# A change to a kernel

A Trainium2 kernel in Tile for eight cores. Each change is traced through the code before it is run; then its result is given, and at the end why.

## The inputs

From the reference program:

~~~python
D_MODEL = 1024
BATCH = 1
SEQ = 1024
DEPTH = 1
CHUNK = 64
D_MIX = D_MODEL
GDN_HEADS = 4
GDN_HEAD_DIM = 128
GDN_WIDTH = GDN_HEADS * GDN_HEAD_DIM
SC_WIDTH = D_MIX - GDN_WIDTH
SC_GROUPS = 8
GDN_CONV = 4
SC_CONV = 3
D_FF = -(-8 * D_MODEL // (3 * 256)) * 256
RMS_EPS = 1e-6
L2_EPS = 1e-6
Q_OFF = 0
K_OFF = GDN_WIDTH
V_OFF = 2 * GDN_WIDTH
Z_OFF = 3 * GDN_WIDTH
A_OFF = 4 * GDN_WIDTH
BETA_OFF = A_OFF + GDN_HEADS
SCB_OFF = BETA_OFF + GDN_HEADS
SCC_OFF = SCB_OFF + SC_WIDTH
SCH_OFF = SCC_OFF + SC_WIDTH
D_IN = SCH_OFF + SC_WIDTH
kernel_name = "hybrid_gdn_shortconv_adaln_block"
_drawn_inputs = setup_float32
def setup_float32(seed: int = 0) -> dict:
    key = jax.random.key(0)
    ks = jax.random.split(key, 20)
    f32 = jnp.float32
    nrm = lambda k, shape, scale: jax.random.normal(k, shape, f32) * scale
    dt = jnp.exp(jax.random.uniform(ks[8], (DEPTH, GDN_HEADS), f32, math.log(1e-3), math.log(1e-1)))
    return {
        "x": nrm(ks[0], (BATCH, SEQ, D_MODEL), 1.0),
        "c": nrm(ks[1], (BATCH, D_MODEL), 1.0),
        "w_ada": nrm(ks[2], (DEPTH, D_MODEL, 6 * D_MODEL), 0.5 * D_MODEL ** -0.5),
        "b_ada": nrm(ks[3], (DEPTH, 6 * D_MODEL), 0.02),
        "norm1_w": 1.0 + nrm(ks[4], (DEPTH, D_MODEL), 0.02),
        "w_in": nrm(ks[5], (DEPTH, D_MODEL, D_IN), D_MODEL ** -0.5),
        "conv_qkv_w": nrm(ks[6], (DEPTH, GDN_CONV, 3 * GDN_WIDTH), GDN_CONV ** -0.5),
        "A_log": jnp.log(jax.random.uniform(ks[7], (DEPTH, GDN_HEADS), f32, 1.0, 16.0)),
        "dt_bias": dt + jnp.log(-jnp.expm1(-dt)),
        "gdn_norm_w": 1.0 + nrm(ks[9], (DEPTH, GDN_HEAD_DIM), 0.02),
        "conv_short_w": nrm(ks[10], (DEPTH, SC_CONV, SC_WIDTH), SC_CONV ** -0.5),
        "w_out": nrm(ks[11], (DEPTH, D_MIX, D_MODEL), D_MIX ** -0.5),
        "norm2_w": 1.0 + nrm(ks[12], (DEPTH, D_MODEL), 0.02),
        "w_gate": nrm(ks[13], (DEPTH, D_MODEL, D_FF), D_MODEL ** -0.5),
        "w_up": nrm(ks[14], (DEPTH, D_MODEL, D_FF), D_MODEL ** -0.5),
        "w_down": nrm(ks[15], (DEPTH, D_FF, D_MODEL), D_FF ** -0.5),
        "norm_f_w": 1.0 + nrm(ks[16], (D_MODEL,), 0.02),
    }
def setup_float32(seed=0):
    import zlib
    import numpy as np
    out = dict(_drawn_inputs(seed))
    spreads = {}
    factors = {'norm1_w': 5.691, 'gdn_norm_w': 64.0, 'norm2_w': 53.549, 'norm_f_w': 8.744}
    for name, (base, spread) in spreads.items():
        noise = np.random.default_rng([zlib.crc32(name.encode()), seed]).standard_normal(out[name].shape)
        drawn = base * np.exp(spread * noise) if base else spread * noise
        out[name] = __import__('jax').numpy.asarray(drawn.astype(out[name].dtype))
    for name, factor in factors.items():
        out[name] = (out[name] * factor).astype(out[name].dtype)
    return out
def setup_inputs():
    return {k: jnp.asarray(v).astype(jnp.bfloat16) for k, v in setup_float32(0).items()}
~~~

## The kernel

This version passes the check below.

~~~python
import contextlib
import numpy as np
import ml_dtypes
import concourse.bass as bass
from concourse import mybir
from concourse.replica_groups import get_cc_xor_peer_info
ACT = mybir.ActivationFunctionType
ALU = mybir.AluOpType
AX = mybir.AxisListType
BF = mybir.dt.bfloat16
F32 = mybir.dt.float32
P = 128
LEVELS = (1, 2, 4, 8, 16, 32, 64)
def input_shard_spec():
    eight = ("core_a", "core_b", "hbm")
    return {"w_ada": (None, eight, None), "c": (None, eight),
            "w_gate": (None, None, "hbm"), "w_up": (None, None, "hbm"), "w_down": (None, "hbm", None)}
def _constants():
    i = np.arange(P)
    r, c = i[:, None], i[None, :]
    upper = (r <= c).astype(np.float32)
    mats = [
        (r == c).astype(np.float32),
        upper,
        -upper,
        np.where(c >= r, 0.0, -1e30),
        np.where(r > c, 0.0, -1e30),
    ]
    for s in LEVELS:
        same = (r // (2 * s)) == (c // (2 * s))
        mats.append((same & (r % (2 * s) >= s) & (c % (2 * s) < s)).astype(np.float32))
    return np.concatenate(mats, axis=1).astype(ml_dtypes.bfloat16)
def kernel(tc, ins, outs):
    E_ = mybir.EngineType
    with tc.manual_schedule(engines={E_.PE, E_.Activation, E_.DVE, E_.Pool, E_.SP}):
        _body(tc, ins, outs)
def _body(tc, ins, outs):
    nc = tc.nc
    V, S, G, T = nc.vector, nc.scalar, nc.gpsimd, nc.tensor
    groups = [list(range(8))]
    with tc.sbuf_pool(name="sb", bufs=1) as sb, tc.sbuf_pool(name="wst", bufs=1) as wst, \
            tc.psum_pool(name="ps", bufs=1) as pp:
        def ps(shape, dt=F32):
            return pp.tile(shape, dt, name="g", tag="g", bufs=4)
        def bank(tag, shape, dt=F32):
            return pp.tile(shape, dt, name=tag, tag=tag, bufs=1)
        bulk = []
        def dep(d, prev):
            tc.add_manual_dep(
                d.ins, prev.ins.name,
                mybir.DependencyInfo(mybir.DependencyClass.Sync, mybir.DependencyReason.DATA),
                reason="bounded DMA queue",
            )
        def load(out, in_, depth=3):
            d = nc.sync.dma_start(out=out, in_=in_)
            if len(bulk) >= depth:
                dep(d, bulk[-depth])
            bulk.append(d)
            return d
        const_np = _constants()
        ncm = const_np.shape[1]
        cdram = nc.inline_tensor(const_np, name="cmats")
        cm = sb.tile([P, ncm], BF, name="cm")
        wa = sb.tile([P, 2048], BF, name="wa", tag="oall")
        ccol = sb.tile([P, 1], BF, name="ccol")
        nc.sync.dma_start(out=ccol[:], in_=ins["c"][0, :].rearrange("(p o) -> p o", o=1))
        nc.sync.dma_start(out=wa[:], in_=ins["w_ada"][0, :, 0:2048])
        S.dma_start(out=cm[:, 0:P], in_=cdram[:, 0:P])
        row = lambda ap: ap.rearrange("(r f) -> r f", f=P)
        parc = sb.tile([48, P], BF, name="parc")
        G.dma_start(out=parc[:], in_=row(ins["conv_qkv_w"][0].rearrange("j n -> (j n)")))
        par = sb.tile([P, P], BF, name="par")
        V.memset(par[:], 0.0)
        S.dma_start(out=par[0:48, :], in_=row(ins["b_ada"][0]))
        G.dma_start(out=par[48:56, :], in_=row(ins["norm1_w"][0]))
        S.preload_act_table_set("natural_log_exp_and_others")
        pid = nc.sync.partition_id()
        xt = sb.tile([P, 1024], BF, name="xt")
        nc.sync.dma_start(out=xt[:], in_=ins["x"][0, bass.ds(pid * P, P), :])
        xh = sb.tile([4, 1024], BF, name="xh")
        nc.sync.dma_start(out=xh[:], in_=ins["x"][0, bass.ds(((pid + 7) & 7) * P + 124, 4), :])
        parb = sb.tile([P, P], BF, name="parb")
        V.memset(parb[:], 0.0)
        G.dma_start(out=parb[56:64, :], in_=row(ins["norm2_w"][0]))
        G.dma_start(out=parb[112:124, :], in_=row(ins["conv_short_w"][0].rearrange("j n -> (j n)")))
        G.dma_start(out=parb[124:125, :], in_=ins["gdn_norm_w"][0:1, :])
        dta = sb.tile([P, 8], BF, name="dta")
        G.dma_start(out=dta[:, 0:4], in_=ins["dt_bias"][0:1, :].to_broadcast([P, 4]))
        G.dma_start(out=dta[:, 4:8], in_=ins["A_log"][0:1, :].to_broadcast([P, 4]))
        mask_dram = nc.inline_tensor(
            np.array([[0.0]] + [[1.0]] * 7, dtype=np.float32), name="hmask")
        hm = sb.tile([P, 1], F32, name="hm")
        win = ins["w_in"][0].rearrange("(k p) n -> p k n", p=P)
        wab = sb.tile([P, 8, 8], BF, name="wab")
        def wtile():
            return wst.tile([P, 8, 512], BF, name="win", tag="win", bufs=9)
        def load_win(c0, depth=3):
            t = wtile()
            load(t[:, 0:4, :], win[:, 0:4, c0:c0 + 512], depth)
            load(t[:, 4:8, :], win[:, 4:8, c0:c0 + 512], depth)
            return t
        ones = sb.tile([P, P], BF, name="ones")
        V.memset(ones[:], 1.0)
        nones = sb.tile([P, P], BF, name="nones")
        V.memset(nones[:], -1.0)
        o128 = sb.tile([P, P], BF, name="o128")
        V.memset(o128[:], 1.0 / 128)
        o1024 = sb.tile([P, P], BF, name="o1024")
        V.memset(o1024[:], 1.0 / 1024)
        ceps = sb.tile([P, P], BF, name="ceps")
        V.memset(ceps[:], 2.0 ** -13)
        eps6 = sb.tile([P, 1], F32, name="eps6")
        V.memset(eps6[:], 1e-6)
        epsq = sb.tile([P, 1], F32, name="epsq")
        V.memset(epsq[:], 128e-12)
        mhalf = sb.tile([P, 4], F32, name="mhalf")
        V.memset(mhalf[:], -0.5)
        Q = sb.tile([P, 6, 2, 2, P], BF, name="Q", tag="big6")
        V.memset(Q[:], 0.0)
        Sl = sb.tile([P, 8, 64], BF, name="Sl")
        V.memset(Sl[:, 0, :], 0.0)
        def bc_h(m, n=4):
            return m.unsqueeze(1).to_broadcast([P, n, P])
        dump = bank("q1", [P, 4, P])
        def warm(n, dump=dump):
            for _ in range(n):
                T.matmul(dump[:], ones[:], bc_h(nones[:]), start=True, stop=True, skip_group_check=True)
        warm(7)
        ident = cm[:, 0:P]
        Um = cm[:, P:2 * P]
        nU = cm[:, 2 * P:3 * P]
        maskT = cm[:, 3 * P:4 * P]
        maskS = cm[:, 4 * P:5 * P]
        lvl = {s: cm[:, (5 + i) * P:(6 + i) * P] for i, s in enumerate(LEVELS)}
        ce = sb.tile([P, 1], F32, name="ce")
        S.activation(ce[:], ccol[:], ACT.Exp, scale=-1.0)
        V.tensor_scalar(ce[:], ce[:], 1.0, None, ALU.add)
        V.reciprocal(ce[:], ce[:])
        cact = sb.tile([P, 1], BF, name="cact")
        V.tensor_tensor(cact[:], ccol[:], ce[:], ALU.mult)
        al1 = sb.tile([P, 8, 16], F32, name="al1")
        al2 = sb.tile([P, 8, 32], F32, name="al2")
        rx = sb.tile([P, 8, 192], BF, name="rx")
        Sx = sb.tile([P, 8, 64], BF, name="Sx")
        stack = contextlib.ExitStack()
        cc = stack.enter_context(tc.collective(
            replica_groups=groups, shared_outs=[al1[:], al2[:], rx[:], Sx[:]], sems=4))
        def ada_send(pa, n, al, sem):
            st = sb.tile([P, n], F32, name=f"ms{n}")
            cp = V.tensor_copy(st[:], pa[:])
            inc = cc.remote_dma_broadcast_einops(al[:], st[:], remote_sem=cc.sems[sem], repeat="R p f -> S p R f")
            return cp, inc
        def a2a(dst, src, sem):
            inc = cc.remote_dma_broadcast_einops(dst, src, remote_sem=cc.sems[sem], rearrange="R P S F -> S P R F")
            cc.wait_inc(cc.sems[sem], inc, acquire=[dst])
        pc_ = ps([P, 48], BF)
        T.transpose(pc_[:], parc[:], cm[0:48, 0:48])
        tap = sb.tile([P, 48], F32, name="tap")
        V.tensor_scalar(tap[:], pc_[:], 0.5, None, ALU.mult)
        dgq = sb.tile([P, 3, 16, P], BF, name="dgq", tag="big12")
        dgs = sb.tile([P, 12, P], BF, name="dgs")
        def diag(gi, j, i, eng=V):
            c = j * 12 + gi * 4 + i
            if eng is S:
                S.activation(dgq[:, gi, j * 4 + i, :], ident, ACT.Copy, scale=tap[:, c:c + 1])
            else:
                eng.tensor_scalar(dgq[:, gi, j * 4 + i, :], ident, tap[:, c:c + 1], None, ALU.mult)
        for i in range(4):
            diag(1, 0, i)
        for i in range(2):
            diag(1, 1, i, S)
        diag(1, 3, 0, G)
        pa1 = ps([P, 16])
        for j in range(16):
            T.matmul(pa1[:, j:j + 1], wa[:, j * P:(j + 1) * P], cact[:], start=True, stop=True)
        cp1, inc1 = ada_send(pa1, 16, al1, 0)
        pp_ = ps([P, P], BF)
        T.transpose(pp_[:], par[:], ident)
        parT = sb.tile([P, P], F32, name="parT")
        S.activation(parT[:], pp_[:], ACT.Copy)
        w_k = wtile()
        for k in (0, 2, 4, 6):
            d = nc.sync.dma_start(out=w_k[:, k:k + 2, :], in_=win[:, k:k + 2, 512:1024])
            if k == 2:
                nc.sync.dma_start(out=hm[:], in_=mask_dram[bass.ds(pid, 1), :].to_broadcast([P, 1]))
                nc.sync.dma_start(out=wab[:], in_=win[:, :, 2048:2056])
            if k > 2:
                dep(d, cp1)
                bulk.append(d)
        load(cm[:, P:ncm], cdram[:, P:ncm])
        w_v = load_win(1024)
        w_q = load_win(0)
        w_z = load_win(1536)
        w_sc = load_win(2056 + 512)
        w_sh = load_win(2056 + 1024, 2)
        wa2 = wtile()[:].rearrange("p k n -> p (k n)")
        for hf in range(2):
            load(wa2[:, 2048 * hf:2048 * hf + 2048], ins["w_ada"][0, :, 2048 + 2048 * hf:4096 + 2048 * hf], 2)
        w_sb = load_win(2056, 2)
        nf = sb.tile([P, 1024], BF, name="nf")
        wo = [wtile(), wtile()]
        woutv = ins["w_out"][0].rearrange("(k p) n -> p k n", p=P)
        def load_wo(kh, after):
            for hf in range(2):
                d = load(wo[hf][:, 4 * kh:4 * kh + 4, :], woutv[:, 4 * kh:4 * kh + 4, hf * 512:(hf + 1) * 512], 2)
                if hf == 0:
                    dep(d, after)
        scr = sb.tile([P, 1024], BF, name="scr")
        ssx = sb.tile([P, 4], F32, name="ssx")
        scrh = sb.tile([4, 1024], BF, name="scrh")
        rsx = sb.tile([P, 2], F32, name="rsx")
        for i, (src, dst, n) in enumerate(((xt, scr, P), (xh, scrh, 4))):
            V.scalar_tensor_tensor(dst[:, 0:512], src[:, 0:512], 1.0, src[:, 0:512], ALU.mult, ALU.mult,
                                   accum_out=ssx[0:n, 2 * i:2 * i + 1])
            S.activation(dst[:, 512:1024], src[:, 512:1024], ACT.Square, accum_out=ssx[0:n, 2 * i + 1:2 * i + 2])
        for i in range(2, 4):
            diag(1, 1, i, S)
        for i in range(1, 4):
            diag(1, 3, i, G)
        xn = sb.tile([P, 1024], BF, name="xn", tag="n2")
        for i, n in ((0, P), (1, 4)):
            r = rsx[0:n, i:i + 1]
            V.tensor_scalar(r, ssx[0:n, 2 * i + 1:2 * i + 2], 1.0 / 1024, 1e-6, ALU.mult, ALU.add)
            S.activation(r, ssx[0:n, 2 * i:2 * i + 1], ACT.Ln, scale=1.0 / 1024, bias=r)
            S.activation(r, r, ACT.Exp, scale=-0.5)
        cc.wait_inc(cc.sems[0], inc1, acquire=[al1[:]])
        mod1 = sb.tile([P, 16], F32, name="mod1")
        V.tensor_reduce(out=mod1[:], in_=al1[:].rearrange("p r f -> p f r"), op=ALU.add, axis=AX.X)
        V.tensor_scalar(xn[:, 0:640], xt[:, 0:640], rsx[:, 0:1], None, ALU.mult)
        S.activation(xn[:, 640:1024], xt[:, 640:1024], ACT.Copy, scale=rsx[:, 0:1])
        V.tensor_tensor(mod1[:], mod1[:], parT[:, 0:16], ALU.add)
        G1 = sb.tile([P, 8], F32, name="G1")
        V.scalar_tensor_tensor(G1[:], mod1[:, 8:16], 1.0, parT[:, 48:56], ALU.add, ALU.mult)
        nea = sb.tile([P, 4], F32, name="nea")
        S.activation(nea[:], dta[:, 4:8], ACT.Exp)
        V.tensor_scalar(xh[:], xh[:], rsx[0:4, 1:2], hm[0:4, :], ALU.mult, ALU.mult)
        warm(1)
        shm = sb.tile([P, 8], F32, name="shm")
        V.tensor_scalar(shm[:], mod1[:, 0:8], hm[:], None, ALU.mult)
        warm(3)
        pt = [ps([P, 4, P], BF) for _ in range(2)]
        for k in range(8):
            T.transpose(pt[k // 4][:, k % 4, :], xn[:, k * P:(k + 1) * P], ident)
        pth = ps([P, 8, 4], BF)
        for k in range(8):
            T.transpose(pth[:, k, :], xh[:, k * P:(k + 1) * P], cm[0:4, 0:4])
        warm(3)
        for j in range(4):
            for i in range(4):
                diag(2, j, i, G)
        pb_ = bank("i1", [P, P], BF)
        T.transpose(pb_[:], parb[:], ident)
        parB = sb.tile([P, P], F32, name="parB")
        hT = sb.tile([P, 8, 132], BF, name="hT")
        hh_ = sb.tile([P, 8, 4], F32, name="hh_")
        def hmain(k):
            if k < 4 or k == 7:
                V.tensor_scalar(hT[:, k, 4:132], pt[k // 4][:, k % 4, :], G1[:, k:k + 1], mod1[:, k:k + 1], ALU.mult, ALU.add)
            else:
                S.activation(hT[:, k, 4:132], pt[1][:, k - 4, :], ACT.Identity, scale=G1[:, k:k + 1], bias=mod1[:, k:k + 1])
        for k in (0, 4, 1, 5, 2, 6):
            hmain(k)
        V.tensor_tensor(hh_[:], pth[:], G1[:].unsqueeze(2).to_broadcast([P, 8, 4]), ALU.mult)
        hmain(3)
        V.tensor_tensor(hT[:, :, 0:4], hh_[:], shm[:].unsqueeze(2).to_broadcast([P, 8, 4]), ALU.add)
        hmain(7)
        for i in range(4):
            diag(1, 2, i)
        xT = sb.tile([P, 8, P], BF, name="xT")
        S.activation(parB[:], pb_[:], ACT.Copy)
        KO = (0, 4, 1, 5, 2, 6, 3, 7)
        def run(gen):
            for _ in gen:
                pass
        def g_mm(dst, w, i, halo):
            for n, k in enumerate(KO):
                T.matmul(dst, w[:, k, i * P:(i + 1) * P], hT[:, k, 0 if halo else 4:132], start=n == 0, stop=n == 7)
                if n == 3:
                    yield
        def g_proj_halo(w, o, e0=S, e1=V):
            for pr in range(2):
                t = ps([P, 2, 132])
                for i in range(2):
                    yield from g_mm(t[:, i, :], w, 2 * pr + i, True)
                    if i == 0:
                        yield
                if (e0, e1)[pr] is S:
                    S.activation(o[:, 2 * pr:2 * pr + 2, :], t[:], ACT.Copy)
                else:
                    V.tensor_copy(o[:, 2 * pr:2 * pr + 2, :], t[:])
                yield
        def g_proj_plain(w, t):
            for i in range(4):
                yield from g_mm(t[:, i, :], w, i, False)
                yield
        def conv_mm(t, psb, gi, i, ti):
            for j in range(4):
                T.matmul(t[:, ti, :], dgq[:, gi, j * 4 + i, :], psb[:, i, 1 + j:129 + j], start=j == 0, stop=j == 3)
        tht = [sb.tile([P, 4, P], F32, name=f"tht{i}") for i in range(2)]
        nth = [0]
        def silu2(o, t, n, scale):
            th = tht[nth[0] % 2]
            nth[0] += 1
            S.activation(th[:, 0:n, :], t, ACT.Tanh, scale=scale)
            V.scalar_tensor_tensor(o, th[:, 0:n, :], 1.0, t, ALU.add, ALU.mult)
        def g_conv_silu(psb, gi, o):
            for g in range(2):
                t = ps([P, 2, P])
                for i in range(2):
                    conv_mm(t, psb, gi, 2 * g + i, i)
                    yield
                silu2(o[:, 2 * g:2 * g + 2, :], t[:], 2, 1.0)
        pab = bank("q0", [P, 8])
        for n, k in enumerate(KO):
            T.matmul(pab[:], hT[:, k, 4:132], wab[:, k, :], start=n == 0, stop=n == 7)
        ga = sb.tile([P, 4], F32, name="ga")
        V.tensor_tensor(ga[:], pab[:, 0:4], dta[:, 0:4], ALU.add)
        be = sb.tile([P, 4], F32, name="be")
        gm = sb.tile([P, 4], F32, name="gm")
        V.scalar_tensor_tensor(gm[:], ga[:], -1.0, ga[:], ALU.mult, ALU.max)
        S.activation(be[:], pab[:, 4:8], ACT.Exp, scale=-1.0)
        S.activation(gm[:], gm[:], ACT.Exp, scale=-1.0)
        S.activation(gm[:], gm[:], ACT.Ln, bias=1.0)
        S.preload_act_table_set("exp_and_others")
        V.scalar_tensor_tensor(gm[:], ga[:], 0.0, gm[:], ALU.max, ALU.add)
        gf = sb.tile([P, 4], F32, name="gf")
        V.scalar_tensor_tensor(gf[:], gm[:], -1.0, nea[:], ALU.mult, ALU.mult)
        ghl = sb.tile([P, 2, 4], BF, name="ghl")
        V.tensor_copy(ghl[:, 0, :], gf[:])
        V.tensor_tensor(ghl[:, 1, :], gf[:], ghl[:, 0, :], ALU.subtract)
        gU = sb.tile([P, 2, 4, P], BF, name="gU")
        pk = sb.tile([P, 4, 132], BF, name="pk")
        beta = sb.tile([P, 4], F32, name="beta")
        nbe = sb.tile([P, 4], F32, name="nbe")
        diag(0, 1, 0, S)
        gk = g_proj_halo(w_k, pk, V, S)
        V.tensor_scalar(be[:], be[:], 1.0, None, ALU.add)
        for _ in range(4):
            next(gk)
        V.reciprocal(beta[:], be[:])
        V.tensor_tensor(gU[:, 0], bc_h(Um), ghl[:, 0, :].unsqueeze(2).to_broadcast([P, 4, P]), ALU.mult)
        V.tensor_scalar(nbe[:], be[:], -1.0, None, ALU.mult)
        V.tensor_tensor(gU[:, 1], bc_h(Um), ghl[:, 1, :].unsqueeze(2).to_broadcast([P, 4, P]), ALU.mult)
        run(gk)
        gb = [ghl[:, i, :].unsqueeze(2).to_broadcast([P, 4, P]) for i in range(2)]
        E = sb.tile([P, 4, P], BF, name="E")
        ET = sb.tile([P, 4, P], BF, name="ET")
        egcb = sb.tile([P, 4, P], BF, name="egcb")
        egct = sb.tile([P, 4], F32, name="egct")
        eglc = sb.tile([P, 4], F32, name="eglc")
        kT = sb.tile([P, 4, P], BF, name="kT")
        ksq = sb.tile([P, 4, P], BF, name="ksq")
        tk = []
        vT = sb.tile([P, 4, P], BF, name="vT")
        pv = sb.tile([P, 4, 132], BF, name="pv")
        gv = g_proj_halo(w_v, pv)
        def step(gen, n):
            for _ in range(n):
                next(gen, None)
        for g in range(2):
            t = ps([P, 2, P])
            for i in range(2):
                conv_mm(t, pk, 1, 2 * g + i, i)
            hs = slice(2 * g, 2 * g + 2)
            silu2(kT[:, hs, :], t[:], 2, 1.0)
            V.tensor_tensor(ksq[:, hs, :], kT[:, hs, :], kT[:, hs, :], ALU.mult)
            if g == 0:
                step(gv, 2)
        pgc = bank("q1", [P, 4])
        T.matmul(pgc[:], Um, ghl[:, 0, :], start=True, stop=False)
        T.matmul(pgc[:], Um, ghl[:, 1, :], start=False, stop=True)
        gc = sb.tile([P, 2, 4], F32, name="gc")
        S.activation(gc[:, 0, :], pgc[:], ACT.Copy)
        S.activation(gc[:, 1, :], pgc[:], ACT.Copy, scale=-1.0)
        S.activation(egct[:], pgc[:], ACT.Exp)
        pD = bank("i0", [P, 4, P])
        T.matmul(pD[:], nones[:], gU[:, 0], start=True, stop=False)
        T.matmul(pD[:], nones[:], gU[:, 1], start=False, stop=False)
        T.matmul(pD[:], ident, bc_h(maskS), start=False, stop=True)
        for h in range(4):
            S.activation(E[:, h, :], pD[:, h, :], ACT.Exp, bias=gc[:, 0, h:h + 1])
        step(gv, 2)
        nar = sb.tile([P, 4], F32, name="nar")
        s1 = sb.tile([P, 4], F32, name="s1")
        rec = sb.tile([P, 4], F32, name="rec")
        X = sb.tile([P, 4, P], BF, name="X")
        Xm = sb.tile([P, 7, 4, P], BF, name="Xm", tag="act7")
        pG = []
        for g in range(2):
            t = ps([P, 2, P])
            for hh in range(2):
                h = 2 * g + hh
                T.matmul(t[:, hh, :], kT[:, h, :], kT[:, h, :], start=True, stop=True)
            pG.append(t)
        pss = bank("i1", [P, 4])
        for h in range(4):
            T.matmul(pss[:, h:h + 1], ksq[:, h, :], ones[:, 0:1], start=True, stop=True)
        TW = [sb.tile([P, 2, 2, P], BF, name=f"TW{g}") for g in range(2)]
        V.scalar_tensor_tensor(rec[:], pss[:], 1e-6, nbe[:], ALU.add, ALU.mult)
        V.tensor_scalar(s1[:], pss[:], 1e-6, None, ALU.add)
        V.reciprocal(nar[:], rec[:])
        for h in range(4):
            V.scalar_tensor_tensor(X[:, h, :], pG[h // 2][:, h % 2, :], nar[:, h:h + 1], E[:, h, :], ALU.mult, ALU.mult)
        for g in range(2):
            hs = slice(2 * g, 2 * g + 2)
            V.tensor_tensor(Xm[:, 0, hs], X[:, hs], bc_h(lvl[1], 2), ALU.mult)
            G.tensor_tensor(Xm[:, 1, hs], X[:, hs], bc_h(lvl[2], 2), ALU.mult)
        for g in range(2):
            V.tensor_tensor(TW[g][:, 0], Xm[:, 0, 2 * g:2 * g + 2], bc_h(ident, 2), ALU.add)
        ktok = sb.tile([P, 4, P], BF, name="ktok")
        nkw = sb.tile([P, 4, P], BF, name="nkw")
        kd = sb.tile([P, 4, P], BF, name="kd")
        narE = sb.tile([P, 4], F32, name="narE")
        br = sb.tile([P, 4], F32, name="br")
        eglI = sb.tile([P, 4, P], BF, name="eglI")
        def f_ktok():
            pDT = ps([P, 4, P])
            T.matmul(pDT[:], ones[:], gU[:, 0], start=True, stop=False, skip_group_check=True)
            T.matmul(pDT[:], ones[:], gU[:, 1], start=False, stop=False, skip_group_check=True)
            yield
            S.activation(egcb[:], pDT[:], ACT.Exp)
            S.activation(eglc[:], pDT[:, :, P - 1], ACT.Exp)
            yield
            T.matmul(pDT[:], ident, bc_h(maskT), start=False, stop=True, skip_group_check=True)
            for h in range(4):
                S.activation(ET[:, h, :], pDT[:, h, :], ACT.Exp, bias=gc[:, 1, h:h + 1])
                if h == 1:
                    yield
            yield
            ptk = ps([P, 4, P], BF)
            for h in range(4):
                T.transpose(ptk[:, h, :], kT[:, h, :], ident)
            S.activation(ktok[:], ptk[:], ACT.Copy)
            yield
            G.tensor_tensor(nkw[:], ktok[:], narE[:].unsqueeze(2).to_broadcast([P, 4, P]), ALU.mult)
            G.tensor_tensor(kd[:], ktok[:], ET[:, :, P - 1:P].to_broadcast([P, 4, P]), ALU.mult)
            G.tensor_tensor(eglI[:], bc_h(ident), eglc[:].unsqueeze(2).to_broadcast([P, 4, P]), ALU.mult)
            yield
        gkt = f_ktok()
        step(gv, 4)
        step(gkt, 1)
        for g in range(2):
            q0 = bank(f"i{g}", [P, 2, P])
            for hh in range(2):
                T.matmul(q0[:, hh, :], ident, ident, start=True, stop=False)
                T.matmul(q0[:, hh, :], Xm[:, 0, 2 * g + hh, :], ident, start=False, stop=True)
            S.activation(TW[g][:, 1], q0[:], ACT.Copy)
        fillers = []
        def F(n):
            while n > 0 and fillers:
                gen, left = fillers[0]
                try:
                    next(gen)
                    n -= 1
                    left -= 1
                    if left == 0:
                        fillers.pop(0)
                    else:
                        fillers[0] = (gen, left)
                except StopIteration:
                    fillers.pop(0)
        qT = sb.tile([P, 4, P], BF, name="qT")
        pq = sb.tile([P, 4, 132], BF, name="pq")
        vv = sb.tile([P, 4, P], BF, name="vv")
        qsq = sb.tile([P, 4, P], BF, name="qsq")
        qd = sb.tile([P, 4, P], BF, name="qd")
        attn = sb.tile([P, 4, P], BF, name="attn")
        zs = sb.tile([P, 4, P], BF, name="zs")
        yT = sb.tile([P, 8, P], BF, name="yT")
        pc = sb.tile([P, 4, 132], BF, name="pc")
        uc = sb.tile([P, 4, 132], BF, name="uc")
        sbb = sb.tile([P, 4, P], BF, name="sbb")
        box = {}
        def f_vv():
            ptv = ps([P, 4, P], BF)
            for h in range(4):
                T.transpose(ptv[:, h, :], vT[:, h, :], ident)
            yield
            for g in range(2):
                hs = slice(2 * g, 2 * g + 2)
                V.tensor_tensor(vv[:, hs], ptv[:, hs], br[:, hs].unsqueeze(2).to_broadcast([P, 2, P]), ALU.mult)
                yield
        def f_attn():
            S.activation(qsq[:], qT[:], ACT.Square, scale=1.024)
            G.tensor_tensor(qd[:], qT[:], egcb[:], ALU.mult)
            pKQ = ps([P, 4, P])
            for h in range(4):
                T.matmul(pKQ[:, h, :], kT[:, h, :], qT[:, h, :], start=True, stop=True)
            V.tensor_tensor(attn[:, 0:2], pKQ[:, 0:2], ET[:, 0:2], ALU.mult)
            yield
            V.tensor_tensor(attn[:, 2:4], pKQ[:, 2:4], ET[:, 2:4], ALU.mult)
            yield
        def f_ada2():
            pa2 = ps([P, 32])
            for j in range(32):
                T.matmul(pa2[:, j:j + 1], wa2[:, j * P:(j + 1) * P], cact[:], start=True, stop=True)
                if j % 8 == 7:
                    yield
            _, box["inc2"] = ada_send(pa2, 32, al2, 1)
            yield
        def f_z():
            for g in range(2):
                t = ps([P, 2, P])
                for i in range(2):
                    yield from g_mm(t[:, i, :], w_z, 2 * g + i, False)
                    yield
                silu2(zs[:, 2 * g:2 * g + 2, :], t[:], 2, 0.5)
            G.tensor_scalar(zs[:], zs[:], parB[:, 124:125], 0.5, ALU.mult, ALU.mult)
        def f_sh():
            for pr in range(2):
                t = ps([P, 2, 132])
                for i in range(2):
                    yield from g_mm(t[:, i, :], w_sh, 2 * pr + i, True)
                    if i == 0:
                        yield
                V.tensor_tensor(uc[:, 2 * pr:2 * pr + 2, :], t[:], pc[:, 2 * pr:2 * pr + 2, :], ALU.mult)
                yield
        def f_sb():
            t = ps([P, 4, P])
            yield from g_proj_plain(w_sb, t)
            S.activation(sbb[:], t[:], ACT.Copy)
            yield
        def f_scconv():
            t = ps([P, 4, P])
            for i in range(4):
                for j in range(3):
                    T.matmul(t[:, i, :], dgs[:, j * 4 + i, :], uc[:, i, 2 + j:130 + j], start=j == 0, stop=j == 2)
                yield
            V.tensor_tensor(yT[:, 4:8, :], t[:], sbb[:], ALU.mult)
            yield
        PA = sb.tile([P, 4, P], BF, name="PA")
        oA = sb.tile([P, 4, P], BF, name="oA")
        pO = []
        def f_pa():
            tpa = ps([P, 4, P])
            for h in range(4):
                T.matmul(tpa[:, h, :], TW[h // 2][:, 0, h % 2, :], attn[:, h, :], start=True, stop=True)
            S.activation(PA[:], tpa[:], ACT.Copy)
            yield
            yield
            pOA = ps([P, 4, P])
            for h in range(4):
                T.matmul(pOA[:, h, :], nkw[:, h, :], PA[:, h, :], start=True, stop=True)
            V.tensor_tensor(oA[:], pOA[:], qd[:], ALU.add)
            pO.extend(bank(f"q{g}", [P, 2, P]) for g in range(2))
            for g in range(2):
                for hh in range(2):
                    T.matmul(pO[g][:, hh, :], vv[:, 2 * g + hh, :], PA[:, 2 * g + hh, :], start=hh == 0, stop=False, skip_group_check=True)
            yield
        def f_xt():
            px = ps([P, 8, P], BF)
            for k in range(8):
                T.transpose(px[:, k, :], xt[:, k * P:(k + 1) * P], ident)
                if k == 3:
                    yield
            V.tensor_copy(xT[:], px[:])
            yield
        A = 1000
        gvc, gq, gz = g_conv_silu(pv, 2, vT), g_proj_halo(w_q, pq), f_z()
        gqc = g_conv_silu(pq, 0, qT)
        fillers += [(gv, A), (gvc, A), (gq, 5), (f_vv(), A), (gq, A), (gz, 4), (gqc, A), (f_ada2(), A), (gz, A),
                    (f_attn(), A)]
        for i in range(2, 7):
            G.tensor_tensor(Xm[:, i], X[:], bc_h(lvl[LEVELS[i]]), ALU.mult)
            if i == 3:
                G.tensor_tensor(br[:], s1[:], mhalf[:], ALU.pow)
                G.tensor_tensor(br[:], br[:], beta[:], ALU.mult)
                G.tensor_tensor(narE[:], nar[:], egct[:], ALU.mult)
        qb = [bank(f"q{g}", [P, 256]) for g in range(2)]
        ib = [bank(f"i{g}", [P, 128]) for g in range(2)]
        def lcopy(g, out, src):
            if g:
                V.tensor_copy(out, src)
            else:
                S.activation(out, src, ACT.Copy)
        rest = [(0, i) for i in range(4)] + [(1, 1), (1, 2), (1, 3)] + [(j, i) for j in (2, 3) for i in range(4)]
        for li in range(1, 7):
            s = LEVELS[li]
            nb = 64 // s
            half = lambda ap, b: ap.rearrange("p (b t i) -> p b t i", t=2, i=s)[:, :, b, :]
            for g in range(2):
                qp = qb[g][:, 0:128].rearrange("p (h b i) -> p h b i", h=2, i=s)
                for hh in range(2):
                    T.matmul(qp[:, hh], Xm[:, li, 2 * g + hh, :], half(TW[g][:, 1, hh, :], 1), start=True, stop=True)
                qall = Q[:, li - 1, g].rearrange("p h c -> p (h c)")
                lcopy(g, half(qall, 1), qb[g][:, 0:128].rearrange("p (b i) -> p b i", i=s))
            F(1)
            wadd = []
            for g in range(2):
                tw = TW[g]
                qs = Q[:, li - 1, g]
                tpw = ib[g][:].rearrange("p (h b i) -> p h b i", h=2, i=s)
                tpt = qb[g][:, 128:256].rearrange("p (h b i) -> p h b i", h=2, i=s)
                if li < 6:
                    for hh in range(2):
                        T.matmul(tpw[:, hh], tw[:, 0, hh, :], half(qs[:, hh, :], 1), start=True, stop=True)
                for hh in range(2):
                    T.matmul(tpt[:, hh], ident, half(tw[:, 0, hh, :], 0), start=True, stop=False)
                    T.matmul(tpt[:, hh], qs[:, hh, :], half(tw[:, 0, hh, :], 0), start=False, stop=True)
                dst = half(tw[:, 1].rearrange("p h c -> p (h c)"), 1)
                lcopy(g, half(tw[:, 0].rearrange("p h c -> p (h c)"), 0), qb[g][:, 128:256].rearrange("p (b i) -> p b i", i=s))
                wadd.append((dst, g))
            if li < 6:
                for dst, g in wadd:
                    V.tensor_tensor(dst, dst, ib[g][:].rearrange("p (b i) -> p b i", i=s), ALU.add)
            for eng in (V, S, V if li % 2 else S):
                if rest:
                    diag(0, *rest.pop(0), eng)
            step(gkt, 1)
            if li < 6:
                F(2)
        def diag_sc(j, eng=G):
            eng.tensor_scalar(dgs[:, j, :], ident, parB[:, 112 + j:113 + j], None, ALU.mult)
        for j in range(6):
            diag_sc(j)
        Pk = sb.tile([P, 4, P], BF, name="Pk")
        ABs = sb.tile([P, 4, 2, 192], BF, name="ABs")
        pab_ = [[ps([P, 2, 192]) for e in range(2)], [bank(f"i{e}", [P, 2, 192]) for e in range(2)]]
        for g in range(2):
            for e in range(2):
                for hh in range(2):
                    T.matmul(pab_[g][e][:, hh, 0:P], ident, eglI[:, 2 * g + hh, :], start=hh == 0, stop=False, skip_group_check=True)
        for g in range(2):
            t = bank(f"q{g}", [P, 2, P])
            for hh in range(2):
                T.matmul(t[:, hh, :], TW[g][:, 0, hh, :], kd[:, 2 * g + hh, :], start=True, stop=True)
            if g == 0:
                V.tensor_copy(Pk[:, 0:2, :], t[:])
            else:
                S.activation(Pk[:, 2:4, :], t[:], ACT.Copy)
        F(2)
        for g in range(2):
            for e in range(2):
                for hh in range(2):
                    h = 2 * g + hh
                    T.matmul(pab_[g][e][:, hh, 0:P], nkw[:, h, :], Pk[:, h, :], start=False, stop=False, skip_group_check=True)
                    T.matmul(pab_[g][e][:, hh, P:192], Pk[:, h, :], vv[:, h, 64 * e:64 * e + 64], start=False, stop=hh == 1, skip_group_check=True)
            V.tensor_copy(ABs[:, 2 * g:2 * g + 2, 0, :], pab_[g][0][:])
            abc = S.activation(ABs[:, 2 * g:2 * g + 2, 1, :], pab_[g][1][:], ACT.Copy)
        a2a(rx[:], ABs[:].rearrange("p h e f -> p (h e) f"), 2)
        load_wo(1, abc)
        for j in range(6, 12):
            diag_sc(j, G if j < 9 else V)
        gsh = f_sh()
        F(10)
        fillers += [(g_proj_halo(w_sc, pc, S, S), A), (gsh, 4), (f_pa(), A), (gsh, A), (f_sb(), A), (f_scconv(), A), (f_xt(), A)]
        pS = bank("i0", [P, 64])
        V.tensor_copy(Sl[:, 1, :], rx[:, 0, P:192])
        for j in range(1, 7):
            T.matmul(pS[:], rx[:, j, 0:P], Sl[:, j, :], start=True, stop=True)
            last = V.tensor_tensor(Sl[:, j + 1, :], pS[:], rx[:, j, P:192], ALU.add)
            F(2)
        a2a(Sx[:], Sl[:], 3)
        load_wo(0, last)
        load(nf[:], ins["norm_f_w"].rearrange("(o n) -> o n", o=1).to_broadcast([P, 1024]))
        S.preload_act_table_set("natural_log_exp_and_others")
        pWt = [bank("i1", [P, 4, P]), ps([P, 2, P]), ps([P, 2, P])]
        pW = [pWt[0][:, m, :] for m in range(4)] + [pWt[1 + m // 2][:, m % 2, :] for m in range(4)]
        wfirst, wlast = (0, 4, 6), (3, 5, 7)
        def f_wo():
            for m in range(8):
                for k in range(4, 8):
                    T.matmul(pW[m], wo[m // 4][:, k, (m % 4) * P:(m % 4 + 1) * P], yT[:, k, :],
                             start=(m in wfirst and k == 4), stop=False, skip_group_check=True)
                yield
        fillers.append((f_wo(), A))
        identf = sb.tile([P, P], F32, name="identf")
        V.tensor_copy(identf[:], ident)
        while not pO:
            F(1)
        F(3)
        Sxh = Sx[:].rearrange("p (h e) c -> p h (e c)", e=2)
        cc.wait_inc(cc.sems[1], box["inc2"], acquire=[al2[:]])
        stack.close()
        hx = sb.tile([P, 8, P], BF, name="hx")
        prr = sb.tile([P, 1024], BF, name="prr")
        oall = sb.tile([P, 8, 1024], BF, name="oall", tag="oall")
        G.memset(oall[:, 1:8, :], 0.0)
        cc = stack.enter_context(tc.collective(
            replica_groups=groups, shared_outs=[hx[:], prr[:], oall[:]], sems=6))
        def pair_send(dst, src, sem):
            n = 16
            for arm in tc.SwitchCoreId([mybir.EngineType.Pool], n=128):
                to = get_cc_xor_peer_info(arm.logical, 1)
                assert bin(to.peer_dma_mask).count("1") == n
                cc.remote_dma(dst, src, remote_sem=cc.sems[sem], pid=to.peer_pid,
                              routing_id=to.peer_routing_id, dma_engine_mask=to.peer_dma_mask)
            cc.wait_inc(cc.sems[sem], n, acquire=[dst])
        mod2 = sb.tile([P, 32], F32, name="mod2")
        V.tensor_reduce(out=mod2[:], in_=al2[:].rearrange("p r f -> p f r"), op=ALU.add, axis=AX.X)
        V.tensor_tensor(mod2[:], mod2[:], parT[:, 16:48], ALU.add)
        G2 = sb.tile([P, 8], F32, name="G2")
        V.scalar_tensor_tensor(G2[:], mod2[:, 16:24], 1.0, parB[:, 56:64], ALU.add, ALU.mult)
        rso = sb.tile([P, 4, P], F32, name="rso")
        sqo = sb.tile([P, 4, P], BF, name="sqo")
        zr = sb.tile([P, 4, P], BF, name="zr")
        yz = sb.tile([P, 4, P], BF, name="yz")
        pn2t = bank("i0", [P, 4, P])
        for g in range(2):
            hs = slice(2 * g, 2 * g + 2)
            T.matmul(pn2t[:, hs, :], ceps[:], qsq[:, hs, :], start=g == 0, stop=False, skip_group_check=True)
        for g in range(2):
            hs = slice(2 * g, 2 * g + 2)
            for hh in range(2):
                T.matmul(pO[g][:, hh, :], Sxh[:, 2 * g + hh, :], oA[:, 2 * g + hh, :], start=False, stop=hh == 1, skip_group_check=True)
            S.activation(sqo[:, hs, :], pO[g][:], ACT.Square)
            V.tensor_tensor(yz[:, hs, :], pO[g][:], zs[:, hs, :], ALU.mult)
        for g in range(2):
            hs = slice(2 * g, 2 * g + 2)
            F(1)
            T.matmul(pn2t[:, hs, :], o128[:], sqo[:, hs, :], start=False, stop=g == 1, skip_group_check=True)
            S.activation(rso[:, hs, :], pn2t[:, hs, :], ACT.Ln, bias=epsq[:])
            S.activation(zr[:, hs, :], rso[:, hs, :], ACT.Exp, scale=-0.5)
            V.tensor_tensor(yT[:, hs, :], yz[:, hs, :], zr[:, hs, :], ALU.mult)
        F(1000)
        x1T = sb.tile([P, 8, P], F32, name="x1T", tag="big6")
        sq2 = sb.tile([P, 8, P], BF, name="sq2")
        pn2 = bank("i0", [P, P])
        for m0, m1 in ((0, 4), (4, 6), (6, 8)):
            for k in range(4):
                for m in range(m0, m1):
                    T.matmul(pW[m], wo[m // 4][:, k, (m % 4) * P:(m % 4 + 1) * P], yT[:, k, :],
                             start=False, stop=(m in wlast and k == 3), skip_group_check=True)
        for m in range(8):
            V.scalar_tensor_tensor(x1T[:, m, :], pW[m], mod2[:, m:m + 1], xT[:, m, :], ALU.mult, ALU.add)
            S.activation(sq2[:, m, :], x1T[:, m, :], ACT.Square)
            T.matmul(pn2[:], o1024[:], sq2[:, m, :], start=m == 0, stop=m == 7)
        xg = sb.tile([P, 8, P], BF, name="xg", tag="n2")
        rs2 = sb.tile([P, P], F32, name="rs2")
        rs2b = sb.tile([P, P], BF, name="rs2b")
        S.activation(rs2[:], pn2[:], ACT.Ln, bias=eps6[:])
        S.activation(rs2b[:], rs2[:], ACT.Exp, scale=-0.5)
        h2T = sb.tile([P, 8, P], BF, name="h2T")
        for m in range(8):
            if m < 4:
                G.tensor_scalar(xg[:, m, :], x1T[:, m, :], G2[:, m:m + 1], None, ALU.mult)
            else:
                V.tensor_scalar(xg[:, m, :], x1T[:, m, :], G2[:, m:m + 1], None, ALU.mult)
        for q in range(4):
            V.tensor_tensor(xg[:, 2 * q:2 * q + 2, :], xg[:, 2 * q:2 * q + 2, :], bc_h(rs2b[:], 2), ALU.mult)
            for m in (2 * q, 2 * q + 1):
                if m % 2:
                    S.activation(h2T[:, m, :], xg[:, m, :], ACT.Identity, bias=mod2[:, 8 + m:9 + m])
                else:
                    V.tensor_scalar(h2T[:, m, :], xg[:, m, :], mod2[:, 8 + m:9 + m], None, ALU.add)
        pair_send(hx[:], h2T[:], 4)
        g2b = sb.tile([P, 1024], BF, name="g2b")
        tg = [bank("q0", [P, 512]), bank("q1", [P, 512])]
        for m in range(8):
            T.transpose(tg[m // 4][:, (m % 4) * P:(m % 4 + 1) * P], mod2[:, 24 + m:25 + m].to_broadcast([P, P]), identf[:])
        for q in range(2):
            S.activation(g2b[:, 512 * q:512 * q + 512], tg[q][:], ACT.Copy)
        S.preload_act_table_set("silu_and_others")
        wgv = ins["w_gate"][0].rearrange("(k p) n -> p k n", p=P)
        wuv = ins["w_up"][0].rearrange("(k p) n -> p k n", p=P)
        wdv = ins["w_down"][0].rearrange("(f p) n -> p f n", p=P)
        fgs = [(0, 4), (4, 4), (8, 3)]
        wgu, wds = [], []
        for f0, n in fgs:
            c = slice(f0 * P, (f0 + n) * P)
            gu = []
            for wv in (wgv, wuv):
                wt = wtile()
                load(wt[:, 0:4, 0:n * P], wv[:, 0:4, c])
                load(wt[:, 4:8, 0:n * P], wv[:, 4:8, c])
                gu.append(wt)
            wgu.append(gu)
        for f0, n in fgs:
            wd = wtile()
            wdt = wd[:].rearrange("p k n -> p (k n)").rearrange("p (f n) -> p f n", n=1024)
            for hf in range(2):
                load(wdt[:, 2 * hf:min(n, 2 * hf + 2), :], wdv[:, f0 + 2 * hf:f0 + min(n, 2 * hf + 2), :])
            wds.append(wdt)
        act = sb.tile([P, 2, 11, P], BF, name="act", tag="act7")
        sg = [sb.tile([P, 4, P], BF, name=f"sg{i}") for i in range(2)]
        xnf = sb.tile([P, 1024], F32, name="xnf", tag="big12")
        prs = sb.tile([P, 1024], BF, name="prs")
        blocks = ((0, 512), (512, 896), (896, 1024))
        def down(who, dst, c0, c1, first=True):
            for f in range(11):
                T.matmul(dst, act[:, who, f, :], wds[f // 4][:, f % 4, c0:c1],
                         start=first and f == 0, stop=first and f == 10, skip_group_check=True)
        for who in range(2):
            h = (h2T, hx)[who]
            for gi, (f0, n) in enumerate(fgs):
                pg = ps([P, 4, P])
                for k in range(8):
                    for i in range(n):
                        T.matmul(pg[:, i, :], wgu[gi][0][:, k, i * P:(i + 1) * P], h[:, k, :],
                                 start=k == 0 and i == 0, stop=k == 7 and i == n - 1, skip_group_check=True)
                pu = ps([P, 4, P])
                for i in range(n):
                    for k in range(8):
                        T.matmul(pu[:, i, :], wgu[gi][1][:, k, i * P:(i + 1) * P], h[:, k, :], start=k == 0, stop=k == 7)
                s_ = sg[gi % 2]
                S.activation(s_[:, 0:n, :], pg[:, 0:n, :], ACT.Silu)
                V.tensor_tensor(act[:, who, f0:f0 + n, :], pu[:, 0:n, :], s_[:, 0:n, :], ALU.mult)
            if who == 1:
                continue
            for f in range(11):
                V.tensor_tensor(wds[f // 4][:, f % 4, :], wds[f // 4][:, f % 4, :], g2b[:], ALU.mult)
        for nn, tag in enumerate(("i0", "q0")):
            sl = slice(512 * nn, 512 * nn + 512)
            t = bank(tag, [P, 512])
            down(1, t[:], 512 * nn, 512 * nn + 512)
            if nn == 0:
                V.tensor_copy(prs[:, sl], t[:])
            else:
                S.activation(prs[:, sl], t[:], ACT.Copy)
        pair_send(prr[:], prs[:], 5)
        S.preload_act_table_set("natural_log_exp_and_others")
        pdn = [bank("i1", [P, 512]), bank("q1", [P, 384]), ps([P, 128])]
        for d, (c0, c1) in zip(pdn, blocks):
            for m in range(c0 // P, c1 // P):
                T.matmul(d[:, m * P - c0:m * P - c0 + P], x1T[:, m, :], identf[:], start=m * P == c0, stop=False, skip_group_check=True)
        ssf = sb.tile([P, 4], F32, name="ssf")
        rsf = sb.tile([P, 1], F32, name="rsf")
        for i, (d, (c0, c1)) in enumerate(zip(pdn, blocks)):
            down(0, d[:], c0, c1, False)
            T.matmul(d[:], ident, prr[:, c0:c1], start=False, stop=True, skip_group_check=True)
            S.activation(scr[:, c0:c1], d[:], ACT.Square, accum_out=ssf[:, i:i + 1])
            V.tensor_tensor(xnf[:, c0:c1], d[:], nf[:, c0:c1], ALU.mult)
            if i == 1:
                V.tensor_tensor(ssf[:, 3:4], ssf[:, 0:1], ssf[:, 1:2], ALU.add)
                V.tensor_scalar(ssf[:, 3:4], ssf[:, 3:4], 1.0 / 1024, 1e-6, ALU.mult, ALU.add)
        S.activation(rsf[:], ssf[:, 2:3], ACT.Ln, scale=1.0 / 1024, bias=ssf[:, 3:4])
        S.activation(rsf[:], rsf[:], ACT.Exp, scale=-0.5)
        of = sb.tile([P, 1024], BF, name="of")
        V.tensor_scalar(of[:, 0:512], xnf[:, 0:512], rsf[:], None, ALU.mult)
        S.activation(of[:, 512:832], xnf[:, 512:832], ACT.Copy, scale=rsf[:])
        V.tensor_scalar(of[:, 832:1024], xnf[:, 832:1024], rsf[:], None, ALU.mult)
        dies = ((1, 4), (4, 8))
        for arm in tc.SwitchCoreId([mybir.EngineType.Pool], n=128):
            rank = arm.logical % 8
            for hf in range(2):
                sl = slice(512 * hf, 512 * hf + 512)
                if rank:
                    to = get_cc_xor_peer_info(arm.logical, rank)
                    cc.remote_dma(oall[:, rank, sl], of[:, sl], remote_sem=cc.sems[2 * (rank >= 4) + hf],
                                  pid=to.peer_pid, routing_id=to.peer_routing_id, dma_engine_mask=to.peer_dma_mask)
                    continue
                if hf == 0:
                    cc.wait_entry_barrier(synchronizes=[])
                for d, (r0, r1) in enumerate(dies):
                    n = sum(bin(get_cc_xor_peer_info(arm.logical + r, r).peer_dma_mask).count("1") for r in range(r0, r1))
                    cc.wait_inc(cc.sems[2 * d + hf], n, acquire=[oall[:, r0:r1, sl]])
        stack.close()
        ov = outs[0].rearrange("b (r p) f -> p (b r) f", p=P)
        nc.sync.dma_start(out=ov[:, 0, :], in_=of[:])
        for hf in range(2):
            sl = slice(512 * hf, 512 * hf + 512)
            for r0, r1 in dies:
                nc.sync.dma_start(out=ov[:, r0:r1, sl], in_=oall[:, r0:r1, sl])
~~~

## The check

Each version is built for the chip and then run in the instruction-level simulator with its race detector on. The run must end, and the outputs must be finite and agree with the reference within bounds. A version can fail by a data race, a semaphore race, a deadlock, NaN or inf, wrong values, a read of memory that it has not written, or a refusal by the build. The simulator fills memory that was never written with NaN and refuses most reads of bytes that still belong to an earlier tile. Tile gives a tile its slot at its first write; tiles of one tag take their slots in the order in which the code first writes them, while other ready work may be reordered; a deadlock over slots is found when the kernel is built.

## Change 1, to the kernel above

~~~diff
--- before.py
+++ after.py
@@ -248,6 +248,8 @@
         for j in range(4):
             for i in range(4):
                 diag(2, j, i, G)
+        for i in range(2):
+            diag(0, 0, i, G)
         pb_ = bank("i1", [P, P], BF)
         T.transpose(pb_[:], parb[:], ident)
         parB = sb.tile([P, P], F32, name="parB")
@@ -424,9 +426,7 @@
             T.matmul(pDT[:], ident, bc_h(maskT), start=False, stop=True, skip_group_check=True)
             for h in range(4):
                 S.activation(ET[:, h, :], pDT[:, h, :], ACT.Exp, bias=gc[:, 1, h:h + 1])
-                if h == 1:
-                    yield
-            yield
+                yield
             ptk = ps([P, 4, P], BF)
             for h in range(4):
                 T.transpose(ptk[:, h, :], kT[:, h, :], ident)
@@ -434,7 +434,7 @@
             yield
             G.tensor_tensor(nkw[:], ktok[:], narE[:].unsqueeze(2).to_broadcast([P, 4, P]), ALU.mult)
             G.tensor_tensor(kd[:], ktok[:], ET[:, :, P - 1:P].to_broadcast([P, 4, P]), ALU.mult)
-            G.tensor_tensor(eglI[:], bc_h(ident), eglc[:].unsqueeze(2).to_broadcast([P, 4, P]), ALU.mult)
+            V.tensor_tensor(eglI[:], bc_h(ident), eglc[:].unsqueeze(2).to_broadcast([P, 4, P]), ALU.mult)
             yield
         gkt = f_ktok()
         step(gv, 4)
@@ -558,8 +558,7 @@
         A = 1000
         gvc, gq, gz = g_conv_silu(pv, 2, vT), g_proj_halo(w_q, pq), f_z()
         gqc = g_conv_silu(pq, 0, qT)
-        fillers += [(gv, A), (gvc, A), (gq, 5), (f_vv(), A), (gq, A), (gz, 4), (gqc, A), (f_ada2(), A), (gz, A),
-                    (f_attn(), A)]
+        fillers += [(gv, A), (gvc, A), (gq, 5), (f_vv(), A), (gq, A), (g_proj_halo(w_sc, pc, S, S), A)]
         for i in range(2, 7):
             G.tensor_tensor(Xm[:, i], X[:], bc_h(lvl[LEVELS[i]]), ALU.mult)
             if i == 3:
@@ -569,11 +568,7 @@
         qb = [bank(f"q{g}", [P, 256]) for g in range(2)]
         ib = [bank(f"i{g}", [P, 128]) for g in range(2)]
         def lcopy(g, out, src):
-            if g:
-                V.tensor_copy(out, src)
-            else:
-                S.activation(out, src, ACT.Copy)
-        rest = [(0, i) for i in range(4)] + [(1, 1), (1, 2), (1, 3)] + [(j, i) for j in (2, 3) for i in range(4)]
+            S.activation(out, src, ACT.Copy)
         for li in range(1, 7):
             s = LEVELS[li]
             nb = 64 // s
@@ -584,6 +579,7 @@
                     T.matmul(qp[:, hh], Xm[:, li, 2 * g + hh, :], half(TW[g][:, 1, hh, :], 1), start=True, stop=True)
                 qall = Q[:, li - 1, g].rearrange("p h c -> p (h c)")
                 lcopy(g, half(qall, 1), qb[g][:, 0:128].rearrange("p (b i) -> p b i", i=s))
+            step(gkt, 1)
             F(1)
             wadd = []
             for g in range(2):
@@ -603,10 +599,8 @@
             if li < 6:
                 for dst, g in wadd:
                     V.tensor_tensor(dst, dst, ib[g][:].rearrange("p (b i) -> p b i", i=s), ALU.add)
-            for eng in (V, S, V if li % 2 else S):
-                if rest:
-                    diag(0, *rest.pop(0), eng)
-            step(gkt, 1)
+            if li > 2:
+                step(gkt, 1)
             if li < 6:
                 F(2)
         def diag_sc(j, eng=G):
@@ -639,11 +633,16 @@
             abc = S.activation(ABs[:, 2 * g:2 * g + 2, 1, :], pab_[g][1][:], ACT.Copy)
         a2a(rx[:], ABs[:].rearrange("p h e f -> p (h e) f"), 2)
         load_wo(1, abc)
+        todo = [(0, 2), (0, 3), (1, 1), (1, 2), (1, 3)] + [(j, i) for j in (2, 3) for i in range(4)]
+        for n, (j, i) in enumerate(todo):
+            diag(0, j, i, S if n % 3 == 1 else V)
         for j in range(6, 12):
-            diag_sc(j, G if j < 9 else V)
-        gsh = f_sh()
+            diag_sc(j)
+        while fillers and fillers[0][0] is gq:
+            F(1)
+        fillers[:0] = [(gqc, A), (f_attn(), A)]
         F(10)
-        fillers += [(g_proj_halo(w_sc, pc, S, S), A), (gsh, 4), (f_pa(), A), (gsh, A), (f_sb(), A), (f_scconv(), A), (f_xt(), A)]
+        fillers += [(f_ada2(), A), (gz, A), (f_pa(), A), (f_sb(), A), (f_sh(), A), (f_scconv(), A), (f_xt(), A)]
         pS = bank("i0", [P, 64])
         V.tensor_copy(Sl[:, 1, :], rx[:, 0, P:192])
         for j in range(1, 7):
@@ -653,7 +652,6 @@
         a2a(Sx[:], Sl[:], 3)
         load_wo(0, last)
         load(nf[:], ins["norm_f_w"].rearrange("(o n) -> o n", o=1).to_broadcast([P, 1024]))
-        S.preload_act_table_set("natural_log_exp_and_others")
         pWt = [bank("i1", [P, 4, P]), ps([P, 2, P]), ps([P, 2, P])]
         pW = [pWt[0][:, m, :] for m in range(4)] + [pWt[1 + m // 2][:, m % 2, :] for m in range(4)]
         wfirst, wlast = (0, 4, 6), (3, 5, 7)
@@ -668,7 +666,7 @@
         V.tensor_copy(identf[:], ident)
         while not pO:
             F(1)
-        F(3)
+        S.preload_act_table_set("natural_log_exp_and_others")
         Sxh = Sx[:].rearrange("p (h e) c -> p h (e c)", e=2)
         cc.wait_inc(cc.sems[1], box["inc2"], acquire=[al2[:]])
         stack.close()
~~~

### Trace

1. The hunks in order:
 - Two Pool writes, `diag(0, 0, i, G)`, go into `dgq[:,0,0:2]`.
 - `f_ktok` yields after every `ET` head, so it has eight yields where it had seven or fewer.
 - `eglI` moves from Pool to Vector.
 - The first filler list loses `gz`, `gqc`, `f_ada2` and `f_attn`, and gains the `w_sc` projection (tag "g", 4 buffers).
 - `lcopy` runs on Scalar only. `rest` and its per-level `diag` calls go. `gkt` is stepped once before `F(1)`, and once more for `li > 2`.
 - After the first exchange, `todo` writes 13 diagonals, `diag_sc` 9 to 11 move to Pool, a `while` on `gq` appears, and `gqc` and `f_attn` are put in front. The second list is reordered.
 - The natural-log table preload moves past the `while not pO` loop, and `F(3)` goes.

2. Are all 16 diagonals of group 0 written before `conv_mm(t, psb, 0, ...)` reads them? Pool writes (0,0) and (0,1). `diag(0, 1, 0, S)` writes (1,0). `todo` holds (0,2), (0,3), (1,1), (1,2), (1,3) and eight with j = 2, 3, which is 13. The sum is 2 + 1 + 13 = 16, with none twice. `gqc` now first runs in `F(10)`, after the `todo` loop. `tap` and `ident` are older. Closed by the `fillers[:0]` line standing below `todo`.

3. `gkt` by hand. The yields are: 1 after the two `gU` matmuls, 2 after `egcb`/`eglc`, 3 to 6 after `ET` heads 0 to 3, 7 after `ktok`, 8 after `nkw`/`kd`/`eglI`. One step is taken before the loop. li=1 reaches 2, li=2 reaches 3, li=3 reaches 4 and 5, li=4 reaches 6 and 7, and li=5 reaches 8 and ends. `eglI`, `nkw` and `kd` are first read by matmuls after li=6, so nothing is read unwritten. `narE` comes from Pool in the `i == 3` branch, ahead of the levels.

4. Filler units by hand. Levels 1 to 5 take 3 each and level 6 takes 1, so 16. `gv` had 2+2+4 = 8 steps and is exhausted. `gvc` takes u1 to u4 and its last silu is emitted on the way to u5. `gq` takes u5 to u9, `f_vv` u10 to u12, `gq` u13 to u15 (its eighth yield, `pq` complete). u16, in li=6, pops `gq` and starts `w_sc`. `F(2)` after `Pk` takes `w_sc` to its third yield. The `while` finds `w_sc` at the head and does nothing. `F(10)` gives `gqc` four units, `f_attn` two, and `w_sc` its yields 4 to 7. `vT` is ready before `f_vv`, `pq` before `gqc`, and `qT` before `f_attn`.

5. Does the later end of `pDT` deadlock tag "g"? Counting tiles from `pDT`: `gvc` has two, `gq` one, and `gq`'s second tile at u9 is the fourth after it. u9 is in li=3, while `ET` head 3 is emitted in li=4, after Scalar's `lcopy`, which needs a later PE matmul. Under strict rotation of slots that would be a cycle. The passing code settles whether rotation is strict. The second is four after `gz`'s tile, and its tanh stands on Scalar before `gz`'s tanh. Strict rotation would have hung it, yet that version passes, so any freed slot is taken. At u9 only `pDT` is still open without its last reader: both `gvc` tiles and `gq`'s first have their readers emitted already. A slot is free without anything later. Closed.

6. The other "g" counts. In li=4, `gq`'s second tile, `ptv` and `ptk` are open, with `pDT` already finished: three. At `pab_[0]`, the open `w_sc` tile plus two makes three. In `F(10)`, the `w_sc` tile is open beside `gqc`'s and `pKQ`, each with its reader emitted before the next unit continues. In the Sl loop the 12 units are: one finishing `w_sc`, five for `f_ada2`, six for `gz`. `pa2` ends with its Vector copy before `gz` begins. After that `f_pa`, `f_sb`, `f_sh`, `f_scconv` and `f_xt` run one by one, and `f_wo`'s two tiles take slots only at its first write. No fifth open tile appears.

7. Does the split `w_sc` accumulation get clobbered? The tile is 2×132×4 = 1056 bytes in its own bank. The Trainium skill's PSUM page says a first matmul clears written-bits over the bank and quadrants it writes. The interleaved groups are in other live tiles' banks, and the second half's start comes after the first half is complete. Closed.

8. Semaphores. The sends in emission order were `al1`, `ABs`, `al2`, `Sl`. Now `f_ada2` sends in the sixth trip of the Sl loop, after `ABs` and before `a2a(Sx[:], ...)`: the same order. `box["inc2"]` is set before `cc.wait_inc(cc.sems[1], box["inc2"], ...)`, because `f_ada2` precedes `f_pa` and `while not pO` runs to the latter. Each exchange keeps its own semaphore. The send also comes before `stack.close()`. No cycle closes: its staging copy waits only on PE and earlier Vector work.

9. Activation tables. `gz` uses Tanh at the end of the `while not pO` run. The preload of the natural-log set now stands after that loop, so every Tanh runs under `exp_and_others`. What follows, up to the Ln and Exp of `rso`, is Copy and Square. The ScalarE page of the Trainium skill names tanh in the exp set and both exp and ln in the other. Had the preload stayed, Tanh would have fallen under the wrong set; the move fits the reordering.

10. `eglI` on Vector multiplies a bf16 broadcast by an fp32 broadcast, both in SBUF from partition 0; `hh_` shows mixed widths on Vector. `eglc` is written at yield 2. `lcopy` for g=1 on Scalar reads PSUM and writes SBUF, as g=0 did. Tile orders these by tracked dependencies. `dgs` 9 to 11 on Pool wait behind the exchange, and `f_scconv` reads them long after; no remote send depends on that.

11. `pc` is finished in the first Sl trip, before `f_sh`. `zs` on Pool is emitted before `yz` reads it, and `f_pa` writes `oA` and `PA` before `pO` is used. `f_sb`, `f_sh`, `f_scconv`, `f_xt` and `f_wo` finish by `F(1000)`, ahead of `x1T` reading `xT` and of the final `pW` matmuls. Weight tiles: ten are written before the last block, and `wo[1]` can take `w_k`'s freed slot. The later nine are loaded by SP after all old readers are emitted. Closed.

12. No fault was found. The riskiest change is `pDT` living past `gq`'s second tile; it closes because `silu2(o[:, 2 * g:2 * g + 2, :], t[:], 2, 1.0)` has already given the `gvc` tiles their last readers. What remains is doubt about slot choice and the long reorderings. The forecast is a pass.

Verdict before the run: it passes the check (chance of passing: 86 in 100).

### Result

The version passed the check.

## Why change 1 passed

A near version read memory that it had not written, or went out of bounds:

~~~text
concourse.bass_interp.WorkerFailure: Worker process crashed during simulation: 3 (exit code 1), 4 (exit code 1), 6 (exit code 1)
Worker 3 raised RuntimeError: Attempt to read data for sbuf tensor zs_556 (id: 102) accessed memory that's uninitialized
(The other workers' errors are in this exception's `raised`, and on stderr.)
~~~

From that version to this one:

~~~diff
--- before.py
+++ after.py
@@ -643,5 +643,5 @@
         fillers[:0] = [(gqc, A), (f_attn(), A)]
         F(10)
-        fillers += [(f_ada2(), A), (f_sb(), A), (f_pa(), A), (gz, A), (f_sh(), A), (f_scconv(), A), (f_xt(), A)]
+        fillers += [(f_ada2(), A), (gz, A), (f_pa(), A), (f_sb(), A), (f_sh(), A), (f_scconv(), A), (f_xt(), A)]
         pS = bank("i0", [P, 64])
         V.tensor_copy(Sl[:, 1, :], rx[:, 0, P:192])
@@ -653,5 +653,4 @@
         load_wo(0, last)
         load(nf[:], ins["norm_f_w"].rearrange("(o n) -> o n", o=1).to_broadcast([P, 1024]))
-        S.preload_act_table_set("natural_log_exp_and_others")
         pWt = [bank("i1", [P, 4, P]), ps([P, 2, P]), ps([P, 2, P])]
         pW = [pWt[0][:, m, :] for m in range(4)] + [pWt[1 + m // 2][:, m % 2, :] for m in range(4)]
@@ -668,5 +667,5 @@
         while not pO:
             F(1)
-        F(3)
+        S.preload_act_table_set("natural_log_exp_and_others")
         Sxh = Sx[:].rearrange("p (h e) c -> p h (e c)", e=2)
         cc.wait_inc(cc.sems[1], box["inc2"], acquire=[al2[:]])
~~~

The easiest break is `zs`. `f_z` emits a `silu2` only after four units, and its second half plus the Pool scaling come on the ninth `next`. `yz` reads `zs` before the loop containing `F(1)` and before `F(1000)`.

Here `(gz, A)` stands ahead of `(f_pa(), A)`. The twelve units of the `Sl` loop finish `w_sc` (1) and `f_ada2` (5) and give `gz` six. `while not pO` then runs five units: `gz` 7 and 8, then one whose ninth `next` emits the last `zs` writes and goes on to `f_pa`'s first yield, then `f_pa`'s other two. `pO` cannot be filled before `zs` is written. This rule comes from the code: `F` works from the front of the list.

The near version put `f_sb` and `f_pa` ahead of `gz`. Its twelve units went 1, 5 and 6 of `f_sb`'s nine; the loop took three more of `f_sb` and three of `f_pa`, and `F(3)` gave `gz` only three. No `silu2` had been emitted, so `yz` read an unwritten `zs`, as the message names `zs_556`. With the new order the loop itself drains `gz`, and `F(3)` is not needed.

On a chip. No chip run of this version is shown, and a pass in the simulator leaves that open.

The trace in hindsight. The forecast was right. Step 11 held the decisive fact, "`zs` on Pool is emitted before `yz` reads it", but only asserted it; step 12 ranked `pDT` first instead.

Step 6 is false as worded: "each with its reader emitted before the next unit continues". A `gqc` tile's `silu2` is emitted on the second `next` after the one that opens it, and `pKQ`'s second read comes one unit after its first. Its conclusion, no fifth open tile, still stands.

Step 8 is false: "in the sixth trip of the Sl loop". The send is the sixth unit, in the third trip.

Step 9 is false: "at the end of the `while not pO` run". `gz`'s first Tanh falls in unit eleven of the `Sl` loop, the last in the third of five loop units. Its "wrong set" claim is not run, and the ScalarE page says loads are normally inserted.

Step 10 is too wide: "wait behind the exchange". For this exchange `cc.wait_inc` holds no engine, so they do not wait for its arrivals.

Step 12's doubt about slot choice is settled by the pass; step 5's inference from the passing code holds.

To carry over. When generators that emit work are reordered in a queue, count units up to the first read outside the queue, including code after the last yield, and check that the drain loop's stop condition comes after the writer.
